# A change to a kernel

A Trainium2 kernel in raw Bass. Each change is traced through the code before it is run; then its result is given, and at the end why.

## The inputs

From the reference program:

~~~python
D_MODEL = 2048
BATCH = 1
SEQ = 512
DEPTH = 1
DEC_BATCH = 8
DEC_SEQ = 16
PAST_LEN = 512
CHUNK = 64
CONV_DIM = 1024
CONV_WIDTH = 31
DN_HEADS = 8
DN_DK = 128
DN_DV = 128
DN_KEY = DN_HEADS * DN_DK
DN_VAL = DN_HEADS * DN_DV
DN_CONV_WIDTH = 4
DN_CONV_CH = 2 * DN_KEY + DN_VAL
N_BRANCH = 2
PEER_HEADS = 8
PEER_QDIM = 256
PEER_HALF = PEER_QDIM // 2
N_KEYS = 128
N_EXPERTS = N_KEYS * N_KEYS
PEER_TOPK = 16
PEER_BLOCK = 64
EPS = 1e-6
IN_SPLITS = (2 * CONV_DIM, DN_CONV_CH, DN_HEADS, DN_HEADS, DN_VAL, N_BRANCH * D_MODEL)
IN_DIM = sum(IN_SPLITS)
kernel_name = 'streaming_conv_gdn_peer'
_drawn_inputs = setup_inputs
def setup_inputs(seed: int = 0) -> dict:
    key = jax.random.key(seed)
    ks = jax.random.split(key, 32)
    f32 = jnp.float32
    def nrm(k, shape, s):
        return jax.random.normal(k, shape, f32) * s
    L = DEPTH
    dt = jnp.exp(jax.random.uniform(ks[13], (L, DN_HEADS), f32, np.log(1e-3), np.log(1e-1)))
    return {
        'x_prompt': nrm(ks[0], (BATCH, SEQ, D_MODEL), 1.0),
        'x_sample': nrm(ks[1], (DEC_BATCH, DEC_SEQ, D_MODEL), 1.0),
        'state_conformer_conv': nrm(ks[2], (L, DEC_BATCH, CONV_WIDTH - 1, CONV_DIM), 0.5),
        'state_delta_conv': nrm(ks[3], (L, DEC_BATCH, DN_CONV_WIDTH - 1, DN_CONV_CH), 1.0),
        'state_delta': nrm(ks[4], (L, DEC_BATCH, DN_HEADS, DN_DK, DN_DV), 0.1),
        'norm_mix_g': 1.0 + nrm(ks[5], (L, D_MODEL), 0.02),
        'w_in': nrm(ks[6], (L, D_MODEL, IN_DIM), D_MODEL ** -0.5),
        'conv_dw_w': nrm(ks[7], (L, CONV_WIDTH, CONV_DIM), CONV_WIDTH ** -0.5),
        'conv_dw_b': nrm(ks[8], (L, CONV_DIM), 0.02),
        'conv_ln_g': 1.0 + nrm(ks[9], (L, CONV_DIM), 0.02),
        'conv_ln_b': nrm(ks[10], (L, CONV_DIM), 0.02),
        'conv_pw2': nrm(ks[11], (L, CONV_DIM, D_MODEL), CONV_DIM ** -0.5),
        'dn_conv_w': nrm(ks[12], (L, DN_CONV_WIDTH, DN_CONV_CH), DN_CONV_WIDTH ** -0.5),
        'dn_a_log': jnp.log(jax.random.uniform(ks[14], (L, DN_HEADS), f32, 1.0, 16.0)),
        'dn_dt_bias': dt + jnp.log(-jnp.expm1(-dt)),
        'dn_norm_g': 1.0 + nrm(ks[15], (L, DN_DV), 0.02),
        'dn_w_o': nrm(ks[16], (L, DN_VAL, D_MODEL), DN_VAL ** -0.5),
        'w_out': nrm(ks[17], (L, D_MODEL, D_MODEL), D_MODEL ** -0.5),
        'norm_ffn_g': 1.0 + nrm(ks[18], (L, D_MODEL), 0.02),
        'peer_w_q': nrm(ks[19], (L, D_MODEL, PEER_HEADS * PEER_QDIM), D_MODEL ** -0.5),
        'peer_sub_keys': nrm(ks[20], (L, PEER_HEADS, 2, N_KEYS, PEER_HALF), PEER_HALF ** -0.5),
        'peer_u': nrm(ks[21], (L, N_EXPERTS, D_MODEL), D_MODEL ** -0.5),
        'peer_v': nrm(ks[22], (L, N_EXPERTS, D_MODEL), 0.5),
        'norm_final_g': 1.0 + nrm(ks[23], (D_MODEL,), 0.02),
    }
def setup_inputs(seed=0):
    import zlib
    import numpy as np
    out = dict(_drawn_inputs(seed))
    spreads = {}
    factors = {'conv_ln_b': 8.201,
     'dn_norm_g': 9.749,
     'norm_final_g': 23.699,
     'conv_dw_b': 2.795,
     'conv_ln_g': 3.432,
     'norm_ffn_g': 2.727}
    for name, (base, spread) in spreads.items():
        noise = np.random.default_rng([zlib.crc32(name.encode()), seed]).standard_normal(out[name].shape)
        drawn = base * np.exp(spread * noise) if base else spread * noise
        out[name] = __import__('jax').numpy.asarray(drawn.astype(out[name].dtype))
    for name, factor in factors.items():
        out[name] = (out[name] * factor).astype(out[name].dtype)
    return out
~~~

## The kernel

This version passes the check below. Parts that the changes do not touch are left out, as marked.

~~~python
from contextlib import ExitStack
import concourse.bass as bass
from concourse import mybir
P = 128
D = 2048
NP_TOK = 512
NB, NT = 8, 16
T = NP_TOK + NB * NT
TILES = T // P
PT = NP_TOK // P
KD = D // P
CONV = 1024
# ... lines 13 to 16 left out
PH = 8
TOPK = 16
# ... lines 19 to 21 left out
SLOTS = PH * TOPK
# ... lines 23 to 44 left out
CPAD = NP_TOK + CW - 1 + NB * (NT + CW - 1)
QLEN = QPAD - (DCW - 1)
CLEN = CPAD - (CW - 1)
DT = 3
TD = DT * P
# ... lines 50 to 58 stand in the diff
GTOK = 48
SELW = (3 * DT + 2 * GT) * SLOTS
UW = 2 * UNIT
GB = 8
# ... lines 63 to 66 left out
def build(nc, x_prompt, x_sample, consts, params, conv_prefix, dconv_prefix, state_in, w_ba, w_first, w_units,
          keys, ffn_g, final_g, peer_u, peer_v, u_units, v_units,
          y_prompt, y_sample, conv_new_p, dconv_new_p, state_new_p, conv_new_s, dconv_new_s, state_new_s):
    with ExitStack() as ctx:
        first = ctx.enter_context(ExitStack())
        def sb(name, shape, dt=F32):
            return first.enter_context(nc.sbuf_tensor(name, shape, dt))
        dram = {n: nc.dram_tensor(n, shape, F32, kind="Internal").ap() for n, shape in (
            ("gates_T", (2 * KD, P, T)), ("qkv_dram", (3, P, H * T)), ("conv_dram", (P, NC * T)),
            ("x1_spill", (P, TILES * D)), ("xg_spill", (P, GT, D)), ("gates_dram", (CHUNKS, TD // GTOK, P, ET * GTOK)))}
        gates_T, qkv_dram, conv_dram, x1_spill, xg_spill, gates_dram = (
            dram[n] for n in ("gates_T", "qkv_dram", "conv_dram", "x1_spill", "xg_spill", "gates_dram"))
        first_sems = []
        def sem(name):
            first_sems.append(first.enter_context(nc.semaphore(name)))
# ... lines 82 to 89 stand in the diff
        with ExitStack() as later:
            xhi, xlo = (later.enter_context(nc.sbuf_tensor(n, [P, KD, TD], F32R)) for n in ("xhi", "xlo"))
        CT, QT, VT, KT, XHI, XLO, TM = 0, 5120, 10240, 15360, 20480, 30720, 40960
        HW = 8 * P
        RING = 5
        with ExitStack() as later:
            later.enter_context(nc.sbuf_tensor("first_below_vt", [P, VT], F32))
            hi5, lo5 = (later.enter_context(nc.sbuf_tensor(n, [P, RING, HW], F32R)) for n in ("hi5", "lo5"))
            xhi1, xlo1 = (later.enter_context(nc.sbuf_tensor(n, [P, KD, T], F32R)) for n in ("xhi1", "xlo1"))
        with ExitStack() as later:
            later.enter_context(nc.sbuf_tensor("first_below_kt", [P, KT], F32))
            hi2, lo2 = (later.enter_context(nc.sbuf_tensor(n, [P, 2, HW], F32R)) for n in ("hi2", "lo2"))
        with ExitStack() as later:
            ohi, clo, olo, chi = (later.enter_context(nc.sbuf_tensor(n, [P, 8, T], F32R)) for n in ("ohi", "clo", "olo", "chi"))
        KEEP = 20480
        keep = ctx.enter_context(nc.sbuf_tensor("keep", [P, KEEP], F32))
        ps = [ctx.enter_context(nc.psum_tensor(f"ps{i}", [P, 1024], F32)) for i in range(4)]
        END = 49152
        MRING = 42680
        arena = sb("arena", [P, END - KEEP])
# ... lines 110 to 140 left out
        pace = {e: sem(f"pace_{e}") for e in ("sp", "act", "pe", "dve", "pool")}
# ... lines 142 to 146 left out
        def wreg(eng, name, s, v):
            eng.wait_ge(s, v)
            eng.sem_inc(pace[name], 1)
# ... lines 150 to 172 left out
        CACC = [CPB + CPAD, CPB + 2 * CPAD]
# ... lines 174 to 186 left out
        prefix_done["c"], cstate_out = (ctx.enter_context(nc.semaphore(n)) for n in ("prefix_done_c", "cstate_out"))
# ... lines 188 to 235 left out
        def _(sp):
# ... lines 237 to 244 left out
            for t in range(TILES):
                src = x_prompt[t * P:(t + 1) * P, :] if t < PT else x_sample
                sp.dma_start(xin[:, t, :], src).then_inc(ld_x[t], 16)
                if t == 0:
                    sp.dma_start(cst[:], consts).then_inc(ld_par, 16)
                    sp.dma_start(par[:], params).then_inc(ld_par, 16)
# ... lines 251 to 358 left out
        def _(pe):
# ... lines 360 to 452 left out
            def delta(t, streams, w, tot, gates):
# ... lines 454 to 464 left out
                for g in range(2):
                    pe.matmul(ps[1][:, g * 512:(g + 1) * 512], ones, at(SLOT[3] + g * 512, 512), start=True, stop=True).then_inc(dd["rows"], 1)
# ... lines 467 to 476 left out
                for g in range(2):
                    pe.matmul(ps[1][:, g * 512:(g + 1) * 512], ones, at(SLOT[8] + g * 512, 512), start=True, stop=True).then_inc(dd["rows"], 1)
# ... lines 479 to 578 left out
        def _(act):
            link = Link(act, "act", a_link)
            def high_x(n):
                t, half = n // 2, n % 2
                act.wait_ge(xevac, n + 1)
                act.activation(xhi1[:, 8 * half:8 * half + 8, t * P:(t + 1) * P], xraw[t % 2][:, 8 * half:8 * half + 8, :], ACT.Copy).then_inc(x_hi, 1)
            def high(n, place, wait):
# ... lines 586 to 590 left out
                act.activation(hi_w(place), raw_w(place), ACT.Copy).then_inc(hi_done, 1)
# ... lines 592 to 596 left out
            for t in range(TILES):
# ... lines 598 to 600 left out
                act.activation(xin[:, t, :], xin[:, t, :], ACT.Copy, scale=small[:, 24 + t:25 + t]).then_inc(xscaled, 1)
# ... lines 602 to 609 left out
            for s in ("v", "k"):
                act.sem_inc(silu_done[s], 1)
            for s in qkv_st.values():
                act.sem_inc(s, 16)
# ... lines 614 to 625 left out
            act.sem_inc(ba_act, 1)
            act.sem_inc(norm_root["q"], 1)
# ... lines 628 to 645 left out
            def iteration(c, wait, more):
                for i, kd in enumerate("qkv"):
# ... lines 648 to 654 left out
                    act.activation(seg(qpad(kd), NT + lead, lead)[:, :, lead:], ss, ACT.Copy).then_inc(evac[kd], 1)
# ... lines 656 to 725 left out
            act.activation(at(LMEAN, T), ps[1][:, 0:T], ACT.Copy, scale=1.0 / CONV).then_inc(ln_mean, 1)
# ... lines 727 to 768 left out
            def delta(t, streams, w, tot, s, hi):
# ... lines 770 to 784 left out
                def xc(l):
                    for g in range(2):
# ... lines 787 to 791 left out
                        act.activation(xb[:, 4 * g:4 * g + 4, :], ps8(1)[:, 4 * g:4 * g + 4, :], ACT.Copy).then_inc(dd["xc"], 1)
# ... lines 793 to 799 left out
                def dlc():
                    w(dd["dl"], tot(1, 1))
                    act.activation(atl, ps8(3), ACT.Copy).then_inc(dd["dlc"], 1)
# ... lines 803 to 890 left out
        def _(v):
# ... lines 892 to 913 left out
            def low_x(n):
# ... lines 915 to 917 left out
                v.tensor_tensor(xlo1[:, k8, cols], xraw[t % 2][:, k8, :], xhi1[:, k8, cols].bitcast(F32), ALU.subtract).then_inc(x_lo, 1)
            def low(n, place, wait):
                wait(hi_done, n + 1)
                v.tensor_tensor(lo_w(place), raw_w(place), hi_w(place).bitcast(F32), ALU.subtract).then_inc(lo_done, 1)
# ... lines 922 to 944 left out
            for s in (*conv_done.values(), glu_done, cconv_done):
                v.sem_inc(s, 1)
            for s in norm_done.values():
                v.sem_inc(s, 1)
            v.sem_inc(norm_root["k"], 1)
# ... lines 950 to 953 left out
            v.sem_inc(ba_dve, 1)
# ... lines 955 to 960 left out
            def iteration(c, wait, more):
# ... lines 962 to 1037 left out
                a0, a1 = (at(o, CPAD) for o in CACC)
# ... lines 1039 to 1041 left out
                v.sem_inc(cconv_done, 1)
# ... lines 1043 to 1047 left out
            v.tensor_tensor(cT, cT, mean, ALU.subtract).then_inc(ln_cent, 1)
# ... lines 1049 to 1055 left out
            def delta(t, streams, w, tot, gsrc, bsrc, lk, cols):
# ... lines 1057 to 1061 left out
                v.sem_inc(dd["init"], 1)
# ... lines 1063 to 1069 left out
                v.sem_inc(dd["gexp_in"], 1)
# ... lines 1071 to 1092 left out
                for l in range(lev):
# ... lines 1094 to 1100 left out
                    for g in range(2):
                        hs = slice(4 * g, 4 * g + 4)
                        if l < lev - 1:
# ... lines 1104 to 1106 left out
                            v.tensor_tensor(tb[:, hs, :], tb[:, hs, :], ps8(2)[:, hs, :], ALU.subtract).then_inc(dd["t"], 1)
# ... lines 1108 to 1112 left out
                        v.tensor_tensor(ttb[:, hs, :], ttb[:, hs, :], ps8(3)[:, hs, :], ALU.subtract).then_inc(dd["tt"], 1)
# ... lines 1114 to 1121 left out
                v.tensor_tensor(vc, vc, tb, ALU.subtract).then_inc(dd["r2"], 1)
# ... lines 1123 to 1130 left out
                v.sem_inc(dd["oss"], 1)
# ... lines 1132 to 1163 left out
            v.sem_inc(ready0, 1)
# ... lines 1165 to 1174 left out
        def _(pool):
            def low(n):
# ... lines 1177 to 1179 left out
                pool.tensor_tensor(lo_w(n), raw_w(n), hi_w(n).bitcast(F32), ALU.subtract).then_inc(lo_done, 1)
# ... lines 1181 to 1203 left out
            for s in stage_done.values():
                pool.sem_inc(s, 1)
# ... lines 1206 to 1212 left out
        class Stage:
            def __init__(self, name):
                self.name, self.mem, self.sems = name, ctx.enter_context(ExitStack()), []
                self.pace = {e: self.sem(f"pace_{e}") for e in ("sp", "act", "pe", "dve", "pool")}
                self.run = ctx.enter_context(ExitStack())
            def sb(self, name, shape, dt=F32):
                return self.mem.enter_context(nc.sbuf_tensor(f"{self.name}_{name}", shape, dt))
            def sem(self, name):
                self.sems.append(self.mem.enter_context(nc.semaphore(f"{self.name}_{name}")))
                return self.sems[-1]
            def count(self, eng, name, s, v):
                eng.wait_ge(s, v)
                eng.sem_inc(self.pace[name], 1)
            def block(self):
                return self.run.enter_context(nc.Block())
# ... lines 1228 to 1248 left out
                        sp.sem_clear(s)
        clear_semaphores(first_sems)
        first.close()
        def piece(a, k):
# ... lines 1253 to 1259 stand in the diff
        ring = [at(KT + i * D, UW) for i in range(2)]
        nsm = st.sb("nsm", [P, 4, TILES])
        iota_i, iota16 = st.sb("iota_i", [P, TOPK], mybir.dt.int32), st.sb("iota16", [P, TOPK])
        with ExitStack() as early:
            mhi, mlo = (early.enter_context(nc.sbuf_tensor(f"d_{n}", [P, KD, T], F32R)) for n in ("mhi", "mlo"))
            whi, wlo = (early.enter_context(nc.sbuf_tensor(f"d_{n}", [P, 2, UW], F32R)) for n in ("whi", "wlo"))
# ... lines 1266 to 1270 left out
        spans = [[VT + D, KT], [KT + 2 * UW, KEEP], [D * DT, VT]]
# ... lines 1272 to 1283 left out
        XC = -(-(VT - KD * TD) // TD)
# ... lines 1285 to 1291 left out
        chosen = sel[:, 0:3 * DT * SLOTS].rearrange("p (t a s) -> p a t s", a=3, s=SLOTS)
# ... lines 1293 to 1332 left out
        def _(sp, st=st):
# ... lines 1334 to 1378 left out
            sp.dma_start(xg_spill, x1[:, DT:, :]).then_inc(spill_done, 16)
# ... lines 1380 to 1386 left out
        def _(pe, st=st):
            def merge_half(m, n, r, j, pieces=None):
                slot = m % 2 if type(m) is int else j
# ... lines 1390 to 1423 left out
            pe.sem_inc(w_done, 2)
            pe.wait_ge(m_lo, 8)
            pe.wait_ge(mg_out, MN)
            with pe.Fori(0, NOC - 1) as oc:
                for kh in range(2):
# ... lines 1429 to 1443 left out
                    else:
                        st.count(pe, "pe", wo_mm, oc * TILES + TILES)
                        pe.sem_inc(w_done, 1)
# ... lines 1447 to 1517 left out
        def _(act, st=st):
            def merged(n):
                st.count(act, "act", mg_out, n + 1)
                act.activation(mhi[:, bass.ds(n, 1), :].rearrange("p a t -> p (a t)"), mrow, ACT.Copy).then_inc(m_hi, 1)
            def weight(m, r):
# ... lines 1523 to 1526 left out
                act.activation(whi[:, r, :], ring[r], ACT.Copy).then_inc(w_hi, 1)
            def merge_weight(m, j, ld):
# ... lines 1529 to 1531 left out
                act.activation(wlo[:, j, 0:HW], mraw[j], ACT.Copy).then_inc(mw_hi, 1)
            def split(dst, src, i, s):
                act.activation(dst[:, 2 * i:2 * i + 2, :], src[:, 2 * i:2 * i + 2, :], ACT.Copy).then_inc(s, 1)
# ... lines 1535 to 1561 left out
            def high_rows(t):
                for half in range(2):
                    act.wait_ge(n_tr, 2 * t + half + 1)
                    act.activation(rows_of(mhi, t, half), ps8(TR_BANK[2 * t + half]), ACT.Copy).then_inc(n_hi, 1)
            def query_weight(j, r):
# ... lines 1567 to 1571 left out
                act.activation(whi[:, r, :], ring[r], ACT.Copy).then_inc(w_hi, 1)
# ... lines 1573 to 1585 left out
            act.sem_inc(s_evac, 2)
# ... lines 1587 to 1591 left out
            def scored(i, r, more):
                j = 2 * i + r
                st.count(act, "act", q_mm, j + 1)
                act.activation(qh.rearrange("p (a b) -> p a b", a=2), halves(ps[r][:]), ACT.Copy).then_inc(q_evac, 1)
# ... lines 1596 to 1599 left out
                act.activation(sc[r].rearrange("p a b -> p (a b)"), ps[2 + r][:, 0:T], ACT.Copy).then_inc(s_evac, 1)
# ... lines 1601 to 1612 left out
        def _(v, st=st):
            v.memset(nsm[:, 0, :], 0.0).then_inc(eps_set, 1)
            v.memset(nsm[:, 1, :], EPS).then_inc(eps_set, 1)
            def split_low(lo, src, hi, i, s_hi, s_lo):
                v.wait_ge(s_hi, i + 1)
                part = slice(2 * i, 2 * i + 2)
                v.tensor_tensor(lo[:, part, :], src[:, part, :], hi[:, part, :].bitcast(F32), ALU.subtract).then_inc(s_lo, 1)
# ... lines 1620 to 1624 left out
            def merge(n, r, halves_done):
# ... lines 1626 to 1635 left out
                v.tensor_tensor(lo, mrow, hi.bitcast(F32), ALU.subtract).then_inc(m_lo, 1)
# ... lines 1637 to 1642 left out
            v.sem_inc(wo_add, TILES)
# ... lines 1644 to 1658 left out
            def low_rows(t):
                for half in range(2):
                    v.wait_ge(n_hi, 2 * t + half + 1)
                    v.tensor_tensor(rows_of(mlo, t, half), ps8(TR_BANK[2 * t + half]), rows_of(mhi, t, half).bitcast(F32), ALU.subtract).then_inc(n_lo, 1)
# ... lines 1663 to 1671 left out
            v.sem_inc(tk_done, 2)
# ... lines 1673 to 1729 left out
            def shifts():
                v.tensor_tensor(gate, stf, stf[:, :, 0:1].to_broadcast([P, TILES, TOPK]), ALU.subtract).then_inc(sel_pre, 1)
# ... lines 1732 to 1757 left out
            def head(h, base, before, more):
# ... lines 1759 to 1810 left out
                v.sem_inc(tk_done, 1)
# ... lines 1812 to 1862 left out
            v.sem_inc(xlo_free, 1)
            v.tensor_copy(xlo[:, 0:XC // 2, :], mlo[:, 0:XC // 2, 0:TD]).then_inc(selected, 1)
        @block.gpsimd
        def _(pool, st=st):
# ... lines 1867 to 1869 left out
            with pool.Fori(0, MN) as n:
                for j in range(2):
                    st.count(pool, "pool", mw_hi, n * 2 + (j + 1))
                    pool.tensor_tensor(wlo[:, j, HW:2 * HW], mraw[j], wlo[:, j, 0:HW].bitcast(F32), ALU.subtract).then_inc(mw_lo, 1)
            pool.wait_ge(half_mm, MH)
            with pool.Fori(0, EN // 2) as i:
                for r in range(2):
                    st.count(pool, "pool", w_hi, 2 * i + r + 1)
                    st.count(pool, "pool", w_done, 2 * i + r + 1)
                    pool.tensor_tensor(wlo[:, r, :], ring[r], whi[:, r, :].bitcast(F32), ALU.subtract).then_inc(w_lo, 1)
            with pool.Fori(0, QN // 2) as i:
                for r in range(2):
                    st.count(pool, "pool", w_hi, 2 * i + (EN + r + 1))
                    for part in range(4):
                        cols = slice(part * UW // 4, (part + 1) * UW // 4)
                        ins = pool.tensor_tensor(wlo[:, r, cols], ring[r][:, cols], whi[:, r, cols].bitcast(F32), ALU.subtract)
                    ins.then_inc(w_lo, 1)
        st.end()
        def sb2(name, shape, dt=F32):
            return ctx.enter_context(nc.sbuf_tensor(name, shape, dt))
        def sem2(name):
# ... lines 1891 to 1904 stand in the diff
        chosen2 = sel[:, 0:3 * DT * SLOTS].rearrange("p (a s) -> p a s", s=SLOTS)
        gidx2 = sel[:, 3 * DT * SLOTS:(3 * DT + GT) * SLOTS].rearrange("p (a s) -> p a s", s=SLOTS).bitcast(U32)
        ggate2 = sel[:, (3 * DT + GT) * SLOTS:].rearrange("p (a s) -> p a s", s=SLOTS)
        gbuf, hbuf = sb2("gbuf", [P, TD // GTOK, ET * GTOK]), sb2("hbuf", [P, 2, TD])
        with ExitStack() as later:
            workr = later.enter_context(nc.sbuf_tensor("workr", [P, KD * TD + 4 * D + (2 + VRING) * UNIT], F32R))
        work = sb2("work", [P, KD * TD + 4 * D + (2 + VRING) * UNIT])
# ... lines 1912 to 1918 left out
            return w
        ROWS, RAW = KD * TD, KD * TD + 4 * D
        accT = wk(0, KD, TD)
        urow = [wk(ROWS + i * D, D) for i in range(2)]
# ... lines 1923 to 1929 stand in the diff
        PRE = 4
        pre = [rows2[:, i * UNIT:(i + 1) * UNIT] for i in range(PRE)]
        fin_dense = keep[:, 0:DT * D].rearrange("p (t d) -> p t d", t=DT)
        fin_gain, fin_junk = keep[:, DT * D:(DT + 1) * D], keep[:, (DT + 1) * D:(DT + 2) * D]
        fin_eps = sb2("fin_eps", [P, 1])
        iota_i2 = hbuf[:, 0, 0:NK].bitcast(mybir.dt.int32)
        cur_u, cur_v = sb2("cur_u", [P, 2, GRP // 2], U32), sb2("cur_v", [P, 2, GRP // 2], U32)
        hid, act_w, act_w2 = (sb2(n, [P, GRP]) for n in ("hid", "act_w", "act_w2"))
        fin_small = sb2("fin_small", [P, 3, TILES])
        pace2 = {e: sem2(f"pace2_{e}") for e in ("sp", "act", "pe", "dve", "pool")}
        def wait_count(eng, name, s, v):
            eng.wait_ge(s, v)
            eng.sem_inc(pace2[name], 1)
# ... lines 1943 to 1947 left out
        un_ld, vn_ld = [sem2(f"un_ld{i}") for i in range(2)], [sem2(f"vn_ld{i}") for i in range(VRING)]
        gt_ld = sem2("gt_ld")
        hi_done, lo_done, unit_free, v_mm = (sem2(n) for n in ("hi_done", "lo_done", "unit_free", "v_mm"))
        gelu_done, a_done, v_add, zeroed = (sem2(n) for n in ("gelu_done", "a_done", "v_add", "zeroed"))
        a_mul, a_hi, vhi_done, vlo_done = (sem2(n) for n in ("a_mul", "a_hi", "vhi_done", "vlo_done"))
# ... lines 1953 to 1960 left out
        NBB = GTOK // GB
        NGG = TD // GTOK
# ... lines 1963 to 1968 left out
        VLOADS = 16 * NU // VRING
        def is_first(c):
            return type(c) is int and c == 1
# ... lines 1972 to 1986 left out
        block2 = ctx.enter_context(nc.Block())
        def fin_rows(t):
            return fin_dense[:, t, :] if t < DT else x1g[:, t - DT, :]
        FIN_ORDER = [DT, *range(DT), DT + 1]
        @block2.sync
        def _(sp):
# ... lines 1993 to 1997 left out
            def gate_load(c):
                sp.dma_start(gbuf[:], gates_dram[bass.ds(c, 1)].rearrange("a n j x -> j (a n) x")).then_inc(gt_ld, 16)
# ... lines 2000 to 2002 left out
            for n in range(NGG):
# ... lines 2004 to 2008 left out
                sp.dma_start(gates_dram[:, n].rearrange("c j x -> j c x"), stage[n % 2].rearrange("p (c e) t -> p c (e t)", e=ET)).then_inc(g_out[n % 2], 16)
                if n == HALVES:
                    sp.wait_ge(g_out[1], 16 * (HALVES // 2))
                    sp.dma_start(gbuf[:, 0:HALVES, :], gates_dram[0, 0:HALVES].rearrange("n j x -> j n x")).then_inc(g0_ld, 16)
            def phase(c, par, ut, vt, has_u):
                if is_first(c):
                    pre_next(NU + 4)
# ... lines 2016 to 2022 stand in the diff
                    sp.wait_ge(lo_done, 2 * NU + 2)
                    sp.dma_start(rows2[:, 0:GT * D], x1_spill[:, DT * D:]).then_inc(x1g_ld, 16)
                elif has_u:
                    for j in range(NU):
# ... lines 2027 to 2033 stand in the diff
            sp.dma_start(fin_gain, final_g).then_inc(f_gain, 16)
            sp.wait_ge(v_mm, LAST * KD + 2 * 5 + 4)
            sp.dma_start(fin_dense.rearrange("p t d -> p (t d)"), x1_spill[:, 0:DT * D]).then_inc(f_ld, 16)
# ... lines 2037 to 2042 left out
        def _(pe):
            for a in range(3):
                for t in range(DT):
# ... lines 2046 to 2048 left out
            pe.sem_inc(g_mm, 2)
            pe.sem_inc(unit_free, 2)
            pe.sem_inc(v_mm, 4)
# ... lines 2052 to 2058 left out
            def first_table(n, r, tile, bank, quarters=range(4)):
                half = r
                out = ps[0][:, bank * 512:bank * 512 + TD]
# ... lines 2062 to 2066 left out
                for quarter in quarters:
                    for m in range(6 * quarter, 6 * quarter + 6):
# ... lines 2069 to 2071 left out
                        else:
# ... lines 2073 to 2075 left out
                            mmi = pe.matmul(out, l3[:, k, :], xhi[:, 8 * half + k, :], start=False, stop=half == 1 and k == 7)
                if 3 in quarters:
                    mmi.then_inc(unit_free, 1)
# ... lines 2079 to 2083 left out
            with pe.Fori(0, (NQ - 4 * NU) // 2) as i:
                for r in range(2):
                    group(i * 2 + (4 * NU + r), r)
            def phase(c, par, ut, vt, has_u):
# ... lines 2088 to 2113 stand in the diff
            for t in range(DT):
                for half in range(2):
                    n = 2 * t + half
                    if n >= 4:
# ... lines 2118 to 2122 left out
        def _(act):
            act.sem_inc(g_evac, 2)
            act.sem_inc(gelu_done, 2)
            act.wait_ge(sel_cp, 3)
            def weigh(q):
                act.wait_ge(oh_row, q + 1)
                for b in range(GB // 2):
                    row = oneh[q % 2][1][:, b, :]
                    m = act.activation(row, row, ACT.Copy, scale=selT[:, 2, q * GB + b:q * GB + b + 1])
                m.then_inc(oh_done, 1)
            def high_pre(m):
                act.wait_ge(pre_ld[m % PRE], 16 * (m // PRE) + 16)
                act.wait_ge(unit_free, m + 1)
                act.activation(whi[:, m % 2, :], pre[m % PRE], ACT.Copy).then_inc(hi_done, 1)
            def second_table(n, r):
                act.dma_start(vraw[r], v_units[bass.ds(n, 1)].rearrange("a p n -> p (a n)")).then_inc(vn_ld[r], 16)
# ... lines 2139 to 2141 left out
            for n in range(NGG):
# ... lines 2143 to 2146 left out
                for b in range(NBB):
# ... lines 2148 to 2154 left out
                    act.activation(stage[n % 2][:, :, b * GB:(b + 1) * GB],
                                   ps[2 + q % 2][:].rearrange("p (b i) -> p i b", b=GB), ACT.Copy).then_inc(g_evac, 1)
                    unit = q // 4 - 1
                    if q % 4 == 0 and 0 <= unit < NU:
                        if unit + 2 < NU:
                            high_pre(unit + 2)
                        if unit % 2:
                            e = unit // 2
                            act.wait_ge(unit_free, 2 * e + 4)
                            act.activation(a0[:, e, :], ps[0][:, e % 2 * 512:e % 2 * 512 + TD], ACT.Gelu_apprx_tanh).then_inc(gelu_done, 1)
                    if q == 4 * NU + 3:
                        high_pre(NU)
            def high(n, r, ld):
                wait_count(act, "act", un_ld[r], ld)
                wait_count(act, "act", unit_free, n + 1)
                act.activation(whi[:, r, :], uraw[r], ACT.Copy).then_inc(hi_done, 1)
            def gelu_tile(n, r):
# ... lines 2172 to 2189 stand in the diff
                act.activation(act_w[:], hid[:], ACT.Gelu_apprx_tanh).then_inc(ggelu, 1)
            def root(i):
                act.wait_ge(f_ready, i + 1)
                act.activation(fin_junk, fin_rows(FIN_ORDER[i]), ACT.Square, accum_out=fin_small[:, 0, i:i + 1]).then_inc(f_sq, 1)
                act.wait_ge(f_sq, i + 1)
                act.activation(fin_small[:, 1, i:i + 1], fin_small[:, 0, i:i + 1], ACT.Sqrt, bias=fin_eps[:, 0:1], scale=1.0 / D).then_inc(f_root, 1)
            def phase(c, par, ut, vt, has_u):
                first = is_first(c)
                for j in range(NU):
                    if not has_u and j == 4:
# ... lines 2200 to 2203 left out
                    if has_u or j + 2 < NU:
                        second_table(c * NU + (j + 2 - NU), (j + 2) % VRING)
                    if has_u and not (j == NU - 1 and is_last(c)):
# ... lines 2207 to 2209 left out
                            high(c * NU + (j + 1), (j + 1) % 2, c * (8 * NU) + (16 * ((j + 1) // 2) + 16 - 16 * NU))
                    if j % 2 == 0 and (has_u if j else not first):
                        gelu_tile(c * ET + (j // 2 - 1), (j // 2 + 1) % 2)
                    if j == 0 and vt is not None:
# ... lines 2214 to 2223 stand in the diff
                root(i)
        @block2.vector
        def _(v):
            v.memset(fin_small[:], 0.0)
            v.memset(fin_eps[:], EPS).then_inc(f_eps, 1)
            v.wait_ge(sel_tr, 1)
            for a in range(3):
                v.tensor_copy(selT[:, a, :], ps[a // 2][:, (a % 2) * 512:(a % 2) * 512 + TD]).then_inc(sel_cp, 1)
            v.wait_ge(sel_cp, 3)
            v.sem_inc(a_done, 2)
            v.sem_inc(lo_done, 2)
# ... lines 2235 to 2246 left out
            def low_pre(n, slot, r):
                wait_count(v, "dve", hi_done, n + 1)
                v.tensor_tensor(wlo[:, r, :], pre[slot], whi[:, r, :].bitcast(F32), ALU.subtract).then_inc(lo_done, 1)
            def times_stage(n):
                part = a0[:, 0:ET, n * GTOK:(n + 1) * GTOK]
                v.wait_ge(g_evac, (n + 1) * NBB + 2)
                return v.tensor_tensor(part, part, stage[n % 2][:, 0:ET, :], ALU.mult)
# ... lines 2254 to 2260 left out
            for n in range(HALVES, NGG):
# ... lines 2262 to 2266 left out
                if n == HALVES:
                    v.wait_ge(gelu_done, ET + 2)
                if n < NGG - 1:
                    times_stage(n).then_inc(g_mul, 1)
                if n == HALVES + 1:
                    low_pre(NU, NU % PRE, 0)
                if n == HALVES + 2:
# ... lines 2274 to 2285 stand in the diff
            v.sem_inc(gcoef, 1)
            v.wait_ge(xg_ld, 16)
            def low(n, r):
                wait_count(v, "dve", hi_done, n + 1)
                v.tensor_tensor(wlo[:, r, :], uraw[r], whi[:, r, :].bitcast(F32), ALU.subtract).then_inc(lo_done, 1)
# ... lines 2291 to 2307 stand in the diff
                src = ps[1 + (d % 4) // 2][:].rearrange("p (q t) -> p q t", q=2)[:, :, 0:TD]
                if first:
                    v.tensor_copy(accT[:, d:d + 2, :], src).then_inc(v_add, 2)
                else:
# ... lines 2312 to 2325 left out
            def result(i):
                rows = fin_rows(FIN_ORDER[i])
# ... lines 2328 to 2330 left out
                v.scalar_tensor_tensor(rows, rows, fin_small[:, 2, i:i + 1], fin_gain, ALU.mult, ALU.mult).then_inc(f_y, 1)
            def phase(c, par, ut, vt, has_u):
                first = is_first(c)
                for j in range(NU):
                    if not has_u and j == 0:
                        v.wait_ge(v_used, CHUNKS // GT * GRP + 2)
                        v.sem_inc(f_ready, 1)
                    if not has_u and j == NU - 1:
                        v.wait_ge(f_gain, 16)
                        result(0)
                    if has_u and not (j == NU - 1 and is_last(c)):
# ... lines 2342 to 2345 left out
                    if j == 0 and not first:
                        gate(c * ET - 1, ET - 1, 1 - par, c * 16 - 16)
                    if j == 0 and vt is not None:
                        gather_coef(c)
                    if j and j % 2 == 0 and has_u:
# ... lines 2351 to 2353 left out
                        gate(c * ET + e, e, par, c * 16)
                    wait_count(v, "dve", u_ld[j % 2], c * (8 * GRP) + (16 * (j // 2) + 16 - 8 * GRP))
                    row = urow[0 if first and j < 3 else j % 2]
                    v.tensor_tensor_reduce(out=row, in0=row, in1=xg[:, ut, :], scale=1.0, scalar=0.0, op0=ALU.mult,
# ... lines 2358 to 2367 stand in the diff
                        add(c * KD + (2 * j - 2 - KD), (2 * j - 2) % KD, first)
                    if vt is not None:
                        gather_add(c, j, vt)
                if first:
# ... lines 2372 to 2374 left out
                if not has_u:
                    add(c * KD - 2, KD - 2, False)
            phases(v, phase)
            def dense(t):
                for half in range(2):
                    v.wait_ge(f_tr, 2 * t + half + 1)
                    rows = fin_dense[:, t, half * 1024:(half + 1) * 1024]
                    v.tensor_tensor(rows, rows, ps[(2 * t + half) % 4][:], ALU.add).then_inc(f_add, 1)
                v.wait_ge(f_add, 2 * t + 2)
                v.sem_inc(f_ready, 1)
# ... lines 2385 to 2401 left out
            v.sem_inc(f_ready, 1)
# ... lines 2403 to 2405 left out
        def _(pool):
# ... lines 2407 to 2411 left out
            def rows(dst, table, cur, ld):
# ... lines 2413 to 2415 left out
            def phase(c, par, ut, vt, has_u):
# ... lines 2417 to 2423 left out
                for j in range(GRP):
                    h, w = j // QG, j % QG
                    if gu:
                        alone = first and j < 3
                        wait_count(pool, "pool", u_used, c * GRP + (j + (2 if alone and j else 1) - GRP))
                        if first and j == 3:
                            pool.wait_ge(g_out[1], 16 * (NGG // 2))
# ... lines 2431 to 2460 left out
def kernel(**inp):
# ... lines 2462 to 2487 left out
    u_units = a["peer_u"][0].reshape(NK, P, 2, 8, P).transpose(0, 2, 4, 3, 1).reshape(2 * NK, P, UNIT)
    v_units = a["peer_v"][0].reshape(CHUNKS, ET, P, KD // 2, 2, P).transpose(0, 3, 2, 4, 1, 5).reshape(CHUNKS * KD // 2, P, UNIT)
# ... lines 2490 to 2507 left out
    }
    outs = {
        "y_prompt": (NP_TOK, D), "y_sample": (P, D),
# ... lines 2511 to 2517 stand in the diff
    build(nc, *args)
    r = run(nc, [arrays], core_ids=[0])
    g = {k: r.results[0][f"out_{k}"] for k in outs}
# ... lines 2521 to 2530 left out
~~~

## The check

Each version is built for the chip and then run in the instruction-level simulator with its race detector on. The run must end, and the outputs must be finite and agree with the reference within bounds. A version can fail by a data race, a semaphore race, a deadlock, NaN or inf, wrong values, a read of memory that it has not written, or a refusal by the build. The simulator fills memory that was never written with NaN and refuses most reads of bytes that still belong to an earlier tile.

## Change 1, to the kernel above

~~~diff
--- before.py
+++ after.py
@@ -50,9 +50,7 @@
 GT = TILES - DT
 ET = 4
 CHUNKS = NK // ET
-SPLIT = 3
 VRING = 4
-WHOLE = ET - SPLIT
 UNIT = 8 * P
 NU = 2 * ET
 GRP = SLOTS * GT // CHUNKS
@@ -82,8 +80,7 @@
             return first_sems[-1]
         with ExitStack() as later:
             later.enter_context(nc.sbuf_tensor("first_const", [P, P], F32))
-            alo0 = later.enter_context(nc.sbuf_tensor("alo0", [P, SPLIT, TD], F32R))
-            vhi1 = later.enter_context(nc.sbuf_tensor("vhi1", [P, SPLIT * P], F32R))
+            alo0 = later.enter_context(nc.sbuf_tensor("alo0", [P, ET, TD], F32R))
             iota_k = later.enter_context(nc.sbuf_tensor("iota_k", [P, NK], F32))
         cst = ctx.enter_context(nc.sbuf_tensor("cst", [P, NCONST, P], F32))
         par = ctx.enter_context(nc.sbuf_tensor("par", [P, PW], F32))
@@ -1253,7 +1250,8 @@
             n = a.shape[1] // 4
             return a[:, k * n:(k + 1) * n, :]
         with ExitStack() as later:
-            alo1 = later.enter_context(nc.sbuf_tensor("alo1", [P, SPLIT, TD], F32R))
+            alo1 = later.enter_context(nc.sbuf_tensor("alo1", [P, ET, TD], F32R))
+        ctx.enter_context(nc.sbuf_tensor("alo1_head", [P, ET * TD - 3 * DT * SLOTS], F32))
         sel = ctx.enter_context(nc.sbuf_tensor("sel", [P, SELW], F32))
         st = Stage("d")
         MN, EN, QN = KD, 2 * NOC, HP
@@ -1891,14 +1889,10 @@
             return ctx.enter_context(nc.semaphore(name))
         whi, wlo = sb2("whi", [P, 2, UNIT], F32R), sb2("wlo", [P, 2, UNIT], F32R)
         with ExitStack() as later:
-            later.enter_context(nc.sbuf_tensor("a_gap", [P, WHOLE, TD], F32))
             a0 = later.enter_context(nc.sbuf_tensor("a0", [P, ET, TD], F32))
-        aT = sb2("aT", [P, 2 * WHOLE, TD])
-        ahi_all, vhi0 = sb2("ahi", [P, 2 * SPLIT, TD], F32R), sb2("vhi", [P, 3, SPLIT * P], F32R)
-        aT = [aT[:, (1 - i) * WHOLE:(2 - i) * WHOLE, :] for i in range(2)]
-        ahi = [ahi_all[:, (1 - i) * SPLIT:(2 - i) * SPLIT, :] for i in range(2)]
+        ahi_all, vhi = sb2("ahi", [P, 2 * ET, TD], F32R), sb2("vhi", [P, 2, UNIT], F32R)
+        ahi = [ahi_all[:, (1 - i) * ET:(2 - i) * ET, :] for i in range(2)]
         alo = [alo0, alo1]
-        vhi = [[vhi0[:, 0, :], vhi0[:, 1, :]], [vhi0[:, 2, :], vhi1[:]]]
         rows2 = keep[:, 2 * KD * TD:2 * KD * TD + 2 * GT * D]
         x1g = rows2[:, 0:GT * D].rearrange("p (t d) -> p t d", t=GT)
         xg = rows2[:, GT * D:2 * GT * D].rearrange("p (t d) -> p t d", t=GT)
@@ -1923,7 +1917,7 @@
         vrow = [wk(ROWS + (2 + i) * D, D) for i in range(2)]
         uraw = [wk(RAW + i * UNIT, UNIT) for i in range(2)]
         vraw = [wk(RAW + (2 + i) * UNIT, UNIT) for i in range(VRING)]
-        vlo = [workr[:, RAW + i * UNIT:RAW + (i + 1) * UNIT].rearrange("p (d e c) -> p d e c", d=2, e=ET)[:, :, WHOLE:, :] for i in range(2, 2 + VRING)]
+        vlo = [workr[:, RAW + i * UNIT:RAW + (i + 1) * UNIT] for i in range(2, 2 + VRING)]
         stage = [wk(0, NK, GTOK), wk(ROWS + D, NK, GTOK)]
         oneh = [[wk(RAW + (2 * (1 - i) + q) * GB * NK, GB, NK) for q in range(2)] for i in range(2)]
         selT = wk(ROWS, 3, TD)
@@ -2016,7 +2010,7 @@
                     pre_next(NU + 5)
                     for n in range(2):
                         sp.wait_ge(g_out[n], 16 * (NGG // 2))
-                    sp.wait_ge(a_mul, SPLIT)
+                    sp.wait_ge(a_mul, ET)
                     gate_load(1)
                     pre_next(NU + 6)
                     pre_next(NU + 7)
@@ -2027,7 +2021,7 @@
                         wait_count(sp, "sp", lo_done, c * NU + j + 1)
                         sp.dma_start(uraw[j % 2], u_units[bass.ds(c * NU + j, 1)].rearrange("a p n -> p (a n)")).then_inc(un_ld[j % 2], 16)
                         if j == 2:
-                            wait_count(sp, "sp", a_mul, c * SPLIT)
+                            wait_count(sp, "sp", a_mul, c * ET)
                             gate_load(c)
             phases(sp, phase)
             sp.wait_ge(unit_free, CHUNKS * NU + 2)
@@ -2088,26 +2082,20 @@
                 for j in range(NU):
                     if has_u:
                         first_table(c * NU + j, j % 2, c * ET + j // 2, j // 2 % 2)
-                    w4 = vraw[j % VRING].rearrange("p (d e c) -> p d e c", d=2, e=ET)
-                    wait_count(pe, "pe", vn_ld[j % VRING], c * VLOADS + (16 * (j // VRING) + 16 - VLOADS))
+                    vh4, vl4 = (a.rearrange("p (d e c) -> p d e c", d=2, e=ET) for a in (vhi[:, j % 2, :], vlo[j % VRING]))
+                    wait_count(pe, "pe", vlo_done, c * NU + (j + 1 - NU))
                     for q in range(2):
                         d = 2 * j + q
                         out = ps[1 + (d % 4) // 2][:, (d % 2) * 512:(d % 2) * 512 + TD]
                         wait_count(pe, "pe", v_add, c * KD + (d + 1 - KD))
-                        for e in range(WHOLE):
+                        for e in range(ET):
                             if d == 0:
                                 wait_count(pe, "pe", a_done, c * ET + (e + 3 - ET))
-                            pe.matmul(out, w4[:, q, e, :], (a0 if is_first(c) else aT[1 - par])[:, e, :], start=e == 0, stop=False)
-                        wait_count(pe, "pe", vlo_done, c * (2 * NU) + (2 * j + q + 1 - 2 * NU))
-                        for e in range(SPLIT):
-                            if d == 0:
-                                wait_count(pe, "pe", a_done, c * ET + (WHOLE + e + 3 - ET))
-                            vh = vhi[j % 2][q][:, e * P:(e + 1) * P]
-                            vl = vlo[j % VRING][:, q, e, :]
+                            vh, vl = vh4[:, q, e, :], vl4[:, q, e, :]
                             a_h, a_l = ahi[1 - par][:, e, :], alo[1 - par][:, e, :]
-                            pe.matmul(out, vh, a_h, start=False, stop=False)
+                            pe.matmul(out, vh, a_h, start=e == 0, stop=False)
                             pe.matmul(out, vh, a_l, start=False, stop=False)
-                            mmi = pe.matmul(out, vl, a_h, start=False, stop=e == SPLIT - 1)
+                            mmi = pe.matmul(out, vl, a_h, start=False, stop=e == ET - 1)
                         mmi.then_inc(v_mm, 1)
             phases(pe, phase)
             pe.wait_ge(v_add, CHUNKS * KD + 4)
@@ -2172,18 +2160,15 @@
                 wait_count(act, "act", unit_free, n * 2 + 4)
                 wait_count(act, "act", a_done, n + 1)
                 act.activation(hbuf[:, r, :], ps[0][:, r * 512:r * 512 + TD], ACT.Gelu_apprx_tanh).then_inc(gelu_done, 1)
-            for e in range(SPLIT):
-                act.wait_ge(a_mul, SPLIT)
-                act.activation(ahi[0][:, e, :], a0[:, WHOLE + e, :], ACT.Copy).then_inc(a_hi, 1)
+            for e in range(ET):
+                act.wait_ge(a_mul, ET)
+                act.activation(ahi[0][:, e, :], a0[:, e, :], ACT.Copy).then_inc(a_hi, 1)
             def high_v(c, j):
-                r = j % 2
                 wait_count(act, "act", vn_ld[j % VRING], c * VLOADS + (16 * (j // VRING) + 16 - VLOADS))
-                raw = vraw[j % VRING].rearrange("p (d e c) -> p d e c", d=2, e=ET)[:, :, WHOLE:, :]
-                for d in range(2):
-                    act.activation(vhi[r][d].rearrange("p (e c) -> p e c", e=SPLIT), raw[:, d], ACT.Copy).then_inc(vhi_done, 1)
+                act.activation(vhi[:, j % 2, :], vraw[j % VRING], ACT.Copy).then_inc(vhi_done, 1)
             def high_a(n, e, par):
                 wait_count(act, "act", a_mul, n + 1)
-                act.activation(ahi[par][:, e - WHOLE, :], hbuf[:, e % 2, :], ACT.Copy).then_inc(a_hi, 1)
+                act.activation(ahi[par][:, e, :], hbuf[:, e % 2, :], ACT.Copy).then_inc(a_hi, 1)
             def gather_gelu(c):
                 wait_count(act, "act", u_used, c * GRP + (2 - GRP))
                 wait_count(act, "act", gcoef, c - 1)
@@ -2214,10 +2199,10 @@
                         gather_gelu(c)
                     high_v(c, j)
                     if j == 0 and not first:
-                        high_a(c * SPLIT - 1, ET - 1, 1 - par)
-                    if j % 2 and j >= 2 * WHOLE + 3 and has_u:
+                        high_a(c * ET - 1, ET - 1, 1 - par)
+                    if j % 2 and j >= 3 and has_u:
                         e = (j - 3) // 2
-                        high_a(c * SPLIT + (e - WHOLE), e, par)
+                        high_a(c * ET + e, e, par)
             phases(act, phase)
             gather_gelu(CHUNKS + 1)
             for i in range(1, TILES):
@@ -2274,12 +2259,10 @@
                     early = a0[:, 0:ET, 0:HALVES * GTOK].rearrange("p e (n t) -> p n e t", n=HALVES)
                     v.wait_ge(g0_ld, 16)
                     v.tensor_tensor(early, early, gbuf[:, 0:HALVES, :].rearrange("p n (e t) -> p n e t", e=ET), ALU.mult)
-            times_stage(NGG - 1).then_inc(a_mul, SPLIT)
-            v.wait_ge(a_mul, SPLIT)
-            v.sem_inc(a_done, WHOLE)
-            for e in range(SPLIT):
+            times_stage(NGG - 1).then_inc(a_mul, ET)
+            for e in range(ET):
                 v.wait_ge(a_hi, e + 1)
-                v.tensor_tensor(alo[0][:, e, :], a0[:, WHOLE + e, :], ahi[0][:, e, :].bitcast(F32), ALU.subtract).then_inc(a_done, 1)
+                v.tensor_tensor(alo[0][:, e, :], a0[:, e, :], ahi[0][:, e, :].bitcast(F32), ALU.subtract).then_inc(a_done, 1)
             v.sem_inc(v_add, 4)
             v.sem_inc(u_used, 2)
             v.sem_inc(v_used, 2)
@@ -2291,17 +2274,14 @@
             def gate(n, e, par, ld):
                 wait_count(v, "dve", gelu_done, n + 3)
                 wait_count(v, "dve", gt_ld, ld)
-                rows, out = (a.rearrange("p (n t) -> p n t", t=GTOK) for a in (hbuf[:, e % 2, :], aT[par][:, e, :] if e < WHOLE else hbuf[:, e % 2, :]))
-                v.tensor_tensor(out, rows, gbuf[:, :, e * GTOK:(e + 1) * GTOK], ALU.mult).then_inc(a_done if e < WHOLE else a_mul, 1)
+                rows = hbuf[:, e % 2, :].rearrange("p (n t) -> p n t", t=GTOK)
+                v.tensor_tensor(rows, rows, gbuf[:, :, e * GTOK:(e + 1) * GTOK], ALU.mult).then_inc(a_mul, 1)
             def low_a(n, e, par):
                 wait_count(v, "dve", a_hi, n + 1)
-                v.tensor_tensor(alo[par][:, e - WHOLE, :], hbuf[:, e % 2, :], ahi[par][:, e - WHOLE, :].bitcast(F32), ALU.subtract).then_inc(a_done, 1)
+                v.tensor_tensor(alo[par][:, e, :], hbuf[:, e % 2, :], ahi[par][:, e, :].bitcast(F32), ALU.subtract).then_inc(a_done, 1)
             def low_v(n, r, slot):
-                raw = vraw[slot].rearrange("p (d e c) -> p d e c", d=2, e=ET)[:, :, WHOLE:, :]
-                for d in range(2):
-                    wait_count(v, "dve", vhi_done, n * 2 + (d + 1))
-                    hi = vhi[r][d].rearrange("p (e c) -> p e c", e=SPLIT)
-                    v.tensor_tensor(vlo[slot][:, d], raw[:, d], hi.bitcast(F32), ALU.subtract).then_inc(vlo_done, 1)
+                wait_count(v, "dve", vhi_done, n + 1)
+                v.tensor_tensor(vlo[slot], vraw[slot], vhi[:, r, :].bitcast(F32), ALU.subtract).then_inc(vlo_done, 1)
             def add(n, d, first):
                 wait_count(v, "dve", v_mm, n + 6)
                 wait_count(v, "dve", v_add, n + 1)
@@ -2358,10 +2338,10 @@
                                            op1=ALU.add, accum_out=hid[:, j:j + 1]).then_inc(u_used, 1)
                     low_v(c * NU + (j - NU), j % 2, j % VRING)
                     if j == 0 and not first:
-                        low_a(c * SPLIT - 1, ET - 1, 1 - par)
-                    if j % 2 and j >= 2 * WHOLE + 3 and has_u:
+                        low_a(c * ET - 1, ET - 1, 1 - par)
+                    if j % 2 and j >= 3 and has_u:
                         e = (j - 3) // 2
-                        low_a(c * SPLIT + (e - WHOLE), e, par)
+                        low_a(c * ET + e, e, par)
                     if first and j == 1:
                         v.wait_ge(g_out[0], 16 * (NGG // 2))
                     if j or not first:
@@ -2511,7 +2491,7 @@
         "conv_new_p": (NC, P, CW - 1), "dconv_new_p": (P, 3 * H, DCW - 1), "state_new_p": (P, H * P),
         "conv_new_s": (NC * NB, P, CW - 1), "dconv_new_s": (P, 3 * H * NB, DCW - 1), "state_new_s": (P, H * NB * P),
     }
-    nc = bacc.Bacc("TRN2", target_bir_lowering=False, num_devices=1, dynamic_dma_scratch_size=8192)
+    nc = bacc.Bacc("TRN2", target_bir_lowering=False, num_devices=1, dynamic_dma_scratch_size=2048)
     arrays = {f"in_{k}": np.ascontiguousarray(v) for k, v in ins.items()}
     args = [nc.dram_tensor(k, v.shape, F32, kind="ExternalInput").ap() for k, v in arrays.items()]
     args += [nc.dram_tensor(f"out_{k}", s, F32, kind="ExternalOutput").ap() for k, s in outs.items()]
~~~

### Trace

1. The hunks in order.
- Constants: `SPLIT` and `WHOLE` go.
- First overlay: `alo0` grows to `[P, ET, TD]`; `vhi1` goes.
- Second overlay: `alo1` grows, and a permanent `alo1_head` is placed before `sel`.
- Block 2 memory: `a_gap` and `aT` go. `a0` moves, `ahi` holds 2·ET tiles, and `vhi` becomes two full units.
- `vlo`: becomes the whole unit in `workr`.
- sp: waits on `a_mul` use ET.
- pe: every tile takes three F32R matmuls, with one `vlo_done` wait per unit; the `vn_ld` wait goes.
- act: four first copies into `ahi[0]`, one copy per V unit, and `high_a` for every e.
- dve: four first lows, `gate` always in place and counted on `a_mul`, `low_a` for every e, one `low_v` instruction.
- Builder: DMA scratch goes from 8192 to 2048.

2. First overlay, in words. Before: `first_const` 0..128, `alo0` 128..1280, `vhi1` 1280..1664, `iota_k` from 1664. Now `alo0` is 4·384 = 1536 words, 128..1664, and `iota_k` still starts at 1664. The new bytes are those of the removed `vhi1`. The first 128 words stay untouched.

3. Second overlay. `chosen` takes 3·3·128 = 1152 words of `sel`. `alo1_head` has 1536 − 1152 = 384 words. `alo1` spans head plus exactly `chosen`; could it reach `gidx2`? Those start at `3 * DT * SLOTS`, right after its end. The head is unwritten at first, but `alo[1]` is read only behind `a_done`. The old `chosen` values are transposed by pe before `v.wait_ge(sel_tr, 1)`, long before the first `low_a`.

4. Block 2 overlay. `ahi_all` is 3072 words; `ahi[1]` is its first half 0..1536 and `ahi[0]` its second. `a0` now has no gap before it, so it coincides with `ahi[1]`. The first copies `ahi[0][:, e, :]` from `a0[:, e, :]` do not overlap. `vhi` lies beyond at 3072..5120, so writing it while `a0` lives is safe.

5. Space. Block 2 before: 768 + 2304 + 1152 = 4224 words. Now: 3072 + 2048 = 5120 words. Growth is 896 words, plus 384 for the head: 1280 words = 5120 bytes. If the scratch is charged per partition, it returns 6144 bytes, leaving 1024 more free than before. Stage d grows only 1536 bytes. The first stage does not grow.

6. Is 2048 bytes of scratch too little for the Pool gathers? The Trainium skill's "DMA: Bandwidth & Descriptors" puts SWDGE rings in an SBUF carveout over groups of 16 partitions, with 16-byte descriptors. 2048 bytes gives 128 entries per partition. A gather of 128 rows at one run per row needs about 8 data descriptors plus a completion one per engine. The `rows` body is left out, as is any size check of the builder, so this stays a small risk without a printed failure.

7. First tile values. `times_stage(NGG - 1).then_inc(a_mul, ET)` takes `a_mul` to 4. act waits 4, and writes `a_hi` 1..4. dve lost its own `a_mul` wait: is its read of `a0` after its own write ordered? `v.wait_ge(a_hi, e + 1)` is met only by act copies that follow `act.wait_ge(a_mul, ET)`, so completion of the write is implied. `a_done` goes 2 → 6. pe at c=1 waits 3, 4, 5, 6.

8. Loop counts at c=1: `gate(4, 0, ...)` takes `a_mul` to 5; `high_a(4)` waits 5 and takes `a_hi` to 5; `low_a(4)` waits 5 and takes `a_done` to 7. Tiles 5 and 6 follow at j=5 and 7. Tile 7 comes at j=0 of c=2: `a_mul` 8, `a_hi` 8, `a_done` 10. pe at c=2 waits 8 + e − 1 = 7..10. At c=32 it waits up to 130; 2 + 4·32 = 130. The counts close.

9. `gate_load(c)` waits `a_mul` ≥ 4c. After the e=3 gate at j=0 of chunk c, the value is 4 + 4(c−1) = 4c. The next gate, at j=2, needs this load, and nothing before the load needs that gate. No cycle. Every gate now counts there, so all readers of `gbuf` are covered.

10. `hbuf` reuse. `gelu_tile(n)` waits `a_done` ≥ n+1. After tile n−2 the value is 2 + (n−1) = n+1. For e=2 at j=6 this needs `low_a` of e=0, which dve issues at j=3. act's `high_a` for e=0 stands at j=3 as well and needs the gate at j=2, whose gelu is act's at j=2. The chain runs forward.

11. Writes to `ahi[1]` at c=1 strike `a0[0]` at j=3. act's own copies of it are past. dve's reads for `alo[0]` precede the gate that raises `a_mul` to 5, and VectorE is a strict FIFO whose held result is also gated by the `a_hi` chain. pe no longer reads `a0`. In a middle chunk, `ahi[par]` was read by pe in chunk c−1. `gelu_tile` for e=0 waits `unit_free` for the first table's units 0 and 1 of chunk c, which pe issues after all those reads; the skill's "TensorE: Matmul & The Clock Gate" says matmuls start and end in program order. The same chain protects `alo[par]`.

12. V units. `high_v` raises `vhi_done` once; `low_v(c*NU + (j - NU))` waits n+1, 1 for the first unit; pe waits `c * NU + (j + 1 - NU)`, also 1. At c=32, j=7 all reach 256. The missing pe wait on `vn_ld` is implied: `vn_ld`, act copy, `vhi_done`, dve, `vlo_done`.

13. `v.tensor_tensor(vlo[slot], vraw[slot], ...)` is in place over 1024 words with the same start and step, so each element is read before its own write; a two-source op has no 2-port mode. act's read of `vraw` ends before `vhi_done`. No raw V bytes are needed afterwards, since pe's fp32 path is gone.

14. Can `vhi[:, j % 2, :]` be overwritten while pe reads unit j−2? In the same iteration `high(c*NU+j+1)` waits `unit_free` ≥ cNU+j+2, so the first table's unit j−1 is done, which pe issued after the values of j−2. In the last phase without `high`, the guard sits in lines left out, with the slot period still two. The guard of `second_table` is left out too; `v_mm` still counts two per unit.

15. pe operands: `vh4` and `vl4` split 1024 as d=2, e=4, c=128, matching the transpose in `v_units`. Both are F32R, as are `ahi` and `alo`. `start=e == 0` occurs only on the first `vh, a_h`, and `stop=e == ET - 1` on the last. Banks are unchanged, guarded by `v_add`. Tile 0 now has the same three-product form as tiles 1..3 had, so its error is of their size.

16. Could the single early `vlo_done` wait lock against dve? dve issues `low_v` for j before `add` of 2j−2, and `low_v` depends on act, on loads and, of pe, only on earlier units. At j=0 the e=3 chain needs unit 7 of the previous chunk's first table, issued before the values of that unit. It closes.

17. Nothing printed fails. The riskiest new access is `high_a` for e=0 into `ahi[1]` over `a0[0]`; `wait_count(act, "act", a_mul, n + 1)` closes it. Remaining doubt lies in the smaller DMA scratch and in left-out waits on the halved V counts. The forecast is a pass.

Verdict before the run: it passes the check (chance of passing: 84 in 100).

### Result

The version failed with a data race.

~~~text
RaceCondition: Single-core race (core 0)
READ(arena) without proper synchronization with prior op WRITE(d_whi) which is Activation instruction #616, but this READ is only synchronized with Activation instructions through #615.
Prior Instruction I-9098 : ACT Activation out=[dt.float32r@d_whi_set:[[4096, 128], [1, 2048]]] in=[dt.float32@keep_set+15360:[[20480, 128], [1, 2048]], 0, 1, 0] func=ActivationFunctionType.Copy  update:S[d_w_hi]++1
Current Instruction I-9380 : DVE TensorTensor out=[dt.float32@arena_set+24248:[[28672, 128], [1, 640]]] in=[dt.float32@arena_set+24248:[[28672, 128], [1, 640]], dt.float32@ps2_set:[[1024, 128], [512, 2], [1, 320]]] op=AluOpType.mult  update:S[d_mg_t]++1
~~~

## Trying a fix

The prior write is ACT's copy of `ring[0]` (keep+15360) into 2048 words of `d_whi` slot 0; the current one is DVE's multiply in stage d, reading 640 words at arena+24248. The arena starts at word 20480, so the read covers 44728..45368, and 44728 is `MRING` + 2048. Before the change, `sel` ended at 22144; 20480 words of `mhi`/`mlo` and the small tiles (56 words, if `nsm` is padded to 24) put `whi` at 42680, exactly `MRING`. The read met slot 1 only. `alo1_head` moves `whi` by 384, so slot 0 spans 43064..45112 and overlaps it, while `MRING` stayed. Stage d has to regain its old layout. Moving `MRING` could strike left-out users, so the fourth `alo1` tile goes into block 2 memory and the head goes away.

~~~diff
--- before.py
+++ after.py
@@ -1251,6 +1251,5 @@
             return a[:, k * n:(k + 1) * n, :]
         with ExitStack() as later:
-            alo1 = later.enter_context(nc.sbuf_tensor("alo1", [P, ET, TD], F32R))
-        ctx.enter_context(nc.sbuf_tensor("alo1_head", [P, ET * TD - 3 * DT * SLOTS], F32))
+            alo1 = later.enter_context(nc.sbuf_tensor("alo1", [P, ET - 1, TD], F32R))
         sel = ctx.enter_context(nc.sbuf_tensor("sel", [P, SELW], F32))
         st = Stage("d")
@@ -1893,5 +1892,6 @@
         ahi_all, vhi = sb2("ahi", [P, 2 * ET, TD], F32R), sb2("vhi", [P, 2, UNIT], F32R)
         ahi = [ahi_all[:, (1 - i) * ET:(2 - i) * ET, :] for i in range(2)]
-        alo = [alo0, alo1]
+        alo1_top = sb2("alo1_top", [P, TD], F32R)
+        alo = [[alo0[:, e, :] for e in range(ET)], [*(alo1[:, e, :] for e in range(ET - 1)), alo1_top[:]]]
         rows2 = keep[:, 2 * KD * TD:2 * KD * TD + 2 * GT * D]
         x1g = rows2[:, 0:GT * D].rearrange("p (t d) -> p t d", t=GT)
@@ -2093,5 +2093,5 @@
                                 wait_count(pe, "pe", a_done, c * ET + (e + 3 - ET))
                             vh, vl = vh4[:, q, e, :], vl4[:, q, e, :]
-                            a_h, a_l = ahi[1 - par][:, e, :], alo[1 - par][:, e, :]
+                            a_h, a_l = ahi[1 - par][:, e, :], alo[1 - par][e]
                             pe.matmul(out, vh, a_h, start=e == 0, stop=False)
                             pe.matmul(out, vh, a_l, start=False, stop=False)
@@ -2263,5 +2263,5 @@
             for e in range(ET):
                 v.wait_ge(a_hi, e + 1)
-                v.tensor_tensor(alo[0][:, e, :], a0[:, e, :], ahi[0][:, e, :].bitcast(F32), ALU.subtract).then_inc(a_done, 1)
+                v.tensor_tensor(alo[0][e], a0[:, e, :], ahi[0][:, e, :].bitcast(F32), ALU.subtract).then_inc(a_done, 1)
             v.sem_inc(v_add, 4)
             v.sem_inc(u_used, 2)
@@ -2279,5 +2279,5 @@
             def low_a(n, e, par):
                 wait_count(v, "dve", a_hi, n + 1)
-                v.tensor_tensor(alo[par][:, e, :], hbuf[:, e % 2, :], ahi[par][:, e, :].bitcast(F32), ALU.subtract).then_inc(a_done, 1)
+                v.tensor_tensor(alo[par][e], hbuf[:, e % 2, :], ahi[par][:, e, :].bitcast(F32), ALU.subtract).then_inc(a_done, 1)
             def low_v(n, r, slot):
                 wait_count(v, "dve", vhi_done, n + 1)
~~~

Stage d gets back the addresses of the passing kernel, so slot 0 of `whi` ends at 44728 where the read begins. Block 2 keeps its total: 384 words leave the head and return as `alo1_top`. `alo1` again covers just the old `chosen` words, and every printed use of `alo` follows the new lists. No count changes. What stays open is block 2, which the failed run never reached: the small DMA scratch and the left-out waits on V units. Chance of passing: 82 in 100.

The patched version passed the check.

The run confirms that the reported race is gone and that the block 2 accesses pass, the smaller DMA scratch included; the patched version was not run on a chip. The patch cures the fault without adding a wait. It keeps all four split tiles and gives up only `alo1` as one tensor. Raising `MRING` by 384 is another place to mend, untried; the worry about its other users was a guess at left-out lines.

## Why change 1 failed

The rule comes from the message and the address arithmetic: a stack-allocated tensor and a fixed-offset view of the same bytes need either disjoint places or an order between any two accesses of which one writes. Before the change, placement alone kept slot 0 of `whi` off this row.

The Trainium skill's "Trainium Architecture — The Big Picture" calls unsynced concurrent access to the same memory a real hazard. A chip can lose merge values (not run).

The trace in hindsight. Step 5 stopped short at "Stage d grows only 1536 bytes." The number is right, but the step treated the growth as a question of room and never asked what lies at the shifted addresses. Step 3 followed `alo1` forward into `chosen` but not `sel` and the tensors behind it.

The printed code shows the danger. `first.close()` frees the arena's place, yet the literal `MRING = 42680` is an absolute position inside it, where stack-allocated tensors of stage "d" lie after the close. The lines of stage "d" that use `MRING`, and those that order its rows against `whi`, are left out, so the read and the missing order come from the message.

Step 17 was wrong in "Nothing printed fails": the printed `alo1_head` moves `whi`, and that move causes the race. It also ranked the wrong access as riskiest. Its handover of `ahi[1]` over `a0` is not what failed, and the patched version keeps that placement.

To carry over. When a tensor is inserted, resized or removed ahead of stack-allocated ones that share space with fixed-offset views of a closed arena, recompute the address of every later tensor against those fixed offsets, not only the total size.
